# Pooling and state-space mixer layer with gated feed-forward block

A Trainium2 kernel in Tile, and a series of changes to it. Each change is traced through the code, then its result is given.

The kernel handles 256 prompt and 32 sample tokens with features on the partitions; each projection splits weights and activations into a high and a low float32r part and, except for a group narrower than 128 columns and the last tile of the down projection, sums three products in PSUM. `project` loads weights on the sync queue, splits them on ScalarE and VectorE, and hands each finished accumulator to an evacuating callback where one is passed, or else returns it to the caller. Convolutions, gates, state updates and norms run on VectorE, ScalarE and GpSimd from tagged SBUF slots, while PSUM is divided into five `acc` and three `aux` slots. The per-token factors of the gated, mixer-output and feed-forward norms come from matmuls against `ones` over squared activations. Data dependencies are tracked automatically, and `keep_in_program_order`, `issue_after` and priorities fix the remaining order where the code asks for it.

## The inputs

The reference program's inputs, by name, type and shape:

~~~text
x_prompt: float32 [1, 256, 2048]
x_sample: float32 [1, 32, 2048]
cache_pool: float32 [1, 1, 15, 1024]
state_ssd_conv: float32 [1, 1, 3, 2560]
state_ssd: float32 [1, 1, 32, 64, 128]
state_ffn_conv: float32 [1, 1, 2, 11264]
norm_mix_pre: float32 [1, 2048]
w_in: float32 [1, 2048, 5664]
w_pool: float32 [1, 4, 256, 256]
pool_scale: float32 [1, 1024]
ssd_conv_w: float32 [1, 4, 2560]
ssd_conv_b: float32 [1, 2560]
ssd_dt_bias: float32 [1, 32]
ssd_a_log: float32 [1, 32]
ssd_d: float32 [1, 32]
ssd_norm: float32 [1, 2048]
w_out: float32 [1, 3072, 2048]
norm_mix_post: float32 [1, 2048]
norm_ffn_pre: float32 [1, 2048]
w_up: float32 [1, 2048, 11264]
ffn_conv_w: float32 [1, 3, 11264]
ffn_conv_b: float32 [1, 11264]
w_down: float32 [1, 5632, 2048]
norm_ffn_post: float32 [1, 2048]
~~~

## The kernel

This version passes the check below. Parts that the changes do not touch are left out, as marked.

~~~python
from contextlib import ExitStack
import concourse.bass as bass
import concourse.tile as tile
from concourse import mybir
from concourse._compat import with_exitstack
from concourse.masks import make_identity
F32 = mybir.dt.float32
F32R = mybir.dt.float32r
AF = mybir.ActivationFunctionType
ALU = mybir.AluOpType
AX = mybir.AxisListType
PSUM = bass.MemoryType.PSUM
DRAM = bass.MemoryType.DRAM
P = 128
TC = {"schedule_with_timeline_sim": True}
D_MODEL = 2048
NP_ = 256
NS = 32
NT = NP_ + NS
D_POOL = 1024
D_SSD = 2048
CONV = 2560
HEADS = 32
D_FF = 5632
EPS = 1e-6
KD = D_MODEL // P
NX = D_SSD // P
NF = D_FF // P
NXC = CONV // P
NU = D_POOL // P
BLK = ((0, P), (P, P), (NP_, NS))
WINDOWS = (2, 4, 8, 16)
HALF = NF // 2
MW = 416
EVAC = 100
SUMS_AFTER = 2
XS_RATE = (0, 0, 1, 0, 1, 0, 1, 0)
Z_RATE = (1, 0, 1, 1, 0, 1, 1, 0)
TAIL = NT - P
# ... lines 40 to 77 left out
):
    nc = tc.nc
    act, dve, pool, pe, sp = nc.scalar, nc.vector, nc.gpsimd, nc.tensor, nc.sync
    def rows(ap):
        return ap.rearrange("o (t p) -> (o t) p", p=P)
    def rows3(ap):
        return ap.rearrange("o r (t p) -> (o r t) p", p=P)
    def rows4(ap):
        return ap.rearrange("o b r (t p) -> (o b r t) p", p=P)
    const = ctx.enter_context(tc.tile_pool(name="const", bufs=1))
    wpool = ctx.enter_context(tc.tile_pool(name="wpool", bufs=4))
    apool = ctx.enter_context(tc.tile_pool(name="apool", bufs=16))
    bpool = ctx.enter_context(tc.tile_pool(name="bpool", bufs=20))
    acc_ps = ctx.enter_context(tc.tile_pool(name="acc_ps", bufs=5, space=PSUM))
    aux_ps = ctx.enter_context(tc.tile_pool(name="aux_ps", bufs=3, space=PSUM))
    dram = ctx.enter_context(tc.tile_pool(name="dram", bufs=1, space=DRAM))
    def aux(shape, name):
        return aux_ps.tile(shape, F32, tag="aux", name=name)
    def atile(name):
        return apool.tile([P, 2, NT], F32R, tag="a", name=name)
    def btile(name):
        return bpool.tile([P, NT], F32, tag="b", name=name)
    def split_from(a, src, scale=None):
        if scale is None:
            act.activation(a[:, 0, :], src, AF.Copy)
            dve.tensor_tensor(a[:, 1, :], src, a[:, 0, :].bitcast(F32), op=ALU.subtract)
        else:
            return (
                act.activation(a[:, 0, :], src, AF.Copy, scale=scale),
                dve.scalar_tensor_tensor(
                    a[:, 1, :], src, scale, a[:, 0, :].bitcast(F32), op0=ALU.mult, op1=ALU.subtract
                ),
            )
    ahead = [0]
    def fetch_w(view, kb, nk, c0, nc_):
        raw = wpool.tile([P, nk, nc_], F32, tag="raw", name="raw")
        with tc.high_priority(offset=ahead[0]):
            sp.dma_start(out=raw, in_=view[:, kb : kb + nk, c0 : c0 + nc_])
        return raw
    def split_w(raw, kb, nk, nc_, after=()):
        out = []
        step = min(nk, 1024 // nc_)
        for k in range(0, nk, step):
            n = min(step, nk - k)
            hi = wpool.tile([P, n, nc_], F32R, tag="hi", name="whi")
            lo = wpool.tile([P, n, nc_], F32R, tag="lo", name="wlo")
            with ExitStack() as order:
                order.enter_context(tc.high_priority(offset=ahead[0]))
                for ins in after:
                    order.enter_context(tc.issue_after(ins.ins))
                act.activation(hi, raw[:, k : k + n, :], AF.Copy)
                dve.tensor_tensor(lo, raw[:, k : k + n, :], hi.bitcast(F32), op=ALU.subtract)
            out.append([(kb + k + i, hi[:, i, :], lo[:, i, :]) for i in range(n)])
        return out
    def split_narrow(raw, kb, nk, nc_, after):
        both = xin.tile([P, nk, 2, nc_], F32R, tag="both", bufs=2, name="both")
        with ExitStack() as order:
            order.enter_context(tc.high_priority(offset=ahead[0]))
            for ins in after:
                order.enter_context(tc.issue_after(ins.ins))
            act.activation(both[:, :, 0, :], raw, AF.Copy)
            dve.tensor_tensor(both[:, :, 1, :], raw, both[:, :, 0, :].bitcast(F32), op=ALU.subtract)
        return [(kb + k, both[:, k, :, :].rearrange("p r c -> p (r c)")) for k in range(nk)]
    def mm3(out, wh, wl, a, start, stop):
        pe.matmul(out, wh, a[:, 0, :], start=start, stop=False)
        pe.matmul(out, wh, a[:, 1, :], start=False, stop=False)
        pe.matmul(out, wl, a[:, 0, :], start=False, stop=stop)
    def project(view, groups, acts, ksplit, before=None, done=None, spare=(), hold=(), behind=None):
        n_all = sum(-(-w // P) for _, w in groups)
        accs = [acc_ps.tile([P, NT], F32, tag="acc", name="acc") for m in range(n_all - len(spare))]
        accs.extend(spare)
        k_first, k_last = ksplit[0][0], ksplit[-1][0] + ksplit[-1][1] - 1
        after = before(*ksplit[0]) if before else None
        for i, (kb, n) in enumerate(ksplit):
            raws = [fetch_w(view, kb, n, c0, w) for c0, w in groups]
            nxt = None
            if before and i + 1 < len(ksplit):
                nxt = before(*ksplit[i + 1])
            m0 = 0
            for raw, (c0, w) in zip(raws, groups):
                if w < P:
                    for k, both in split_narrow(raw, kb, n, w, after or ()):
                        o = accs[m0][: 2 * w, :]
                        pe.matmul(o, both, acts[k][:, 0, :], start=k == k_first, stop=False)
                        pe.matmul(o, both, acts[k][:, 1, :], start=False, stop=k == k_last)
                    continue
                parts = split_w(raw, kb, n, w, ((after or ()) if m0 else ()) + (hold if i else ()))
                for q, part in enumerate(parts):
                    for m in range(w // P):
                        c = slice(m * P, (m + 1) * P)
                        with ExitStack() as order:
                            if behind and part[-1][0] == k_last and m0 + m > SUMS_AFTER:
                                order.enter_context(tc.issue_after(behind[-1].ins))
                            for k, hi, lo in part:
                                mm3(accs[m0 + m], hi[:, c], lo[:, c], acts[k], k == k_first, k == k_last)
                        if done and i + 1 == len(ksplit) and q + 1 == len(parts):
                            done(m0 + m, accs[m0 + m])
                m0 += w // P
            after = nxt
        return accs
    def blocks_out(d, t, src, pool_):
        s = pool_.tile([P, NT], F32, tag="blocks", bufs=1, name="blocks")
        dve.transpose(s, src)
        dv = d[:, t * P : (t + 1) * P].rearrange("(j r) (i f) -> i r j f", r=32, f=32)
        for i in range(4):
            sp.dma_start(out=dv[i], in_=s[32 * i : 32 * (i + 1), :].rearrange("r (j f) -> r j f", f=32))
    K16 = [(0, 8), (8, 8)]
    ident = const.tile([P, P], F32, name="ident")
    make_identity(nc, ident)
    ones = const.tile([P, P], F32, name="ones")
    pool.memset(ones, 1.0)
    tri = const.tile([P, P], F32, name="tri")
# ... lines 190 to 192 left out
    eps_t = const.tile([P, 1], F32, name="eps_t")
    pool.memset(eps_t, EPS)
    warm = const.tile([P, 1], F32, name="warm")
    tc.keep_in_program_order(act.activation(warm, eps_t, AF.Copy))
    rec = const.tile([P, 16], F32, name="rec")
    for t in range(16):
        pool.memset(rec[:, t : t + 1], 1.0 / (t + 1))
    scan_one = const.tile([HEADS, NT], F32, name="scan_one")
# ... lines 201 to 203 left out
    sel = const.tile([HEADS, 2], F32, name="sel")
    pick = const.tile([HEADS, NX], F32, name="pick")
# ... lines 206 to 208 left out
    sel64 = const.tile([HEADS, 2, 64], F32, name="sel64")
    dve.tensor_copy(sel64, sel.unsqueeze(2).broadcast_to([HEADS, 2, 64]))
    NE = 4
    ebuf = []
    for i in range(NE):
        e = const.tile([P, 326], F32, name=f"ebuf{i}")
# ... lines 215 to 217 left out
    xin = start.enter_context(tc.tile_pool(name="xin", bufs=1))
    g0_in = xin.tile([KD, P], F32, name="g0_in")
    act.dma_start(out=g0_in, in_=rows(norm_mix_pre))
    pb_in = xin.tile([108, P], F32, name="pb_in")
# ... lines 222 to 225 left out
    xt = xin.tile([P, 2, D_MODEL], F32, name="xt")
    xs_ = xin.tile([NS, D_MODEL], F32, name="xs_")
    xpv = x_prompt.rearrange("o (b p) d -> p (o b) d", p=P)
    pa_in = xin.tile([124, P], F32, name="pa_in")
# ... lines 230 to 233 left out
    pc_in = xin.tile([120, P], F32, name="pc_in")
    pool.dma_start(out=pc_in, in_=rows4(cache_pool))
    hp = const.tile([HEADS, 3], F32, name="hp")
    for i, v in enumerate((ssd_dt_bias, ssd_a_log, ssd_d)):
        pool.dma_start(out=hp[:, i : i + 1], in_=v.rearrange("o h -> h o"))
    pf_in = xin.tile([NF * 2, 6, P], F32, name="pf_in")
# ... lines 240 to 244 left out
    def columns(src, n, name):
        o = const.tile([P, n], F32, name=name)
        p_ = aux([P, n], "pt")
        pe.transpose(p_, src, ident[:n, :n])
        dve.tensor_copy(o, p_)
        return o
    g_mix_pre = columns(g0_in, KD, "g0")
    xn = []
    xT = xin.tile([P, KD, NT], F32, name="xT")
    xT_d = dram.tile([P, KD, NT], F32, name="xT_d")
    def input_tiles(kb, n):
        c = slice(kb * P, (kb + n) * P)
        sp.dma_start(out=xt[:, :, c], in_=xpv[:, :, c])
# ... lines 258 to 270 left out
    def parameters():
# ... lines 272 to 276 left out
        pah = const.tile([P, 100], F32, name="pah")
        act.activation(pah, pa[:, 0:100], AF.Copy, scale=0.5)
        p_scale = pa[:, 100:108]
        g_ssd = const.tile([P, NX], F32, name="g_ssd")
        act.activation(g_ssd, pa[:, 108:124], AF.Copy, scale=0.5)
        pc = columns(pc_in, 120, "pc")
        pf = const.tile([P, 6, NF * 2], F32, name="pf")
# ... lines 284 to 289 left out
    prm = []
    def first_in(kb, n):
        if kb == 12:
            prm.extend(parameters())
        return input_tiles(kb, n)
    win = w_in.rearrange("o (k p) c -> p (o k) c", p=P)
    O_Z, O_X = D_POOL, D_POOL + D_SSD
    O_B, O_C, O_DT = O_X + D_SSD, O_X + D_SSD + 256, O_X + CONV
# ... lines 298 to 301 left out
    ssum = xin.tile([P, 3], F32, name="ssum")
    pool.memset(ssum, 1.0)
    junk = xin.tile([P, D_MODEL], F32, name="junk")
# ... lines 305 to 307 left out
    rs = xin.tile([P, 3], F32, name="rs")
# ... lines 309 to 315 left out
    rstd = const.tile([P, NT], F32, tag="spread", bufs=3, name="rstd")
# ... lines 317 to 320 left out
    mp = mixer.enter_context(tc.tile_pool(name="mixer", bufs=1))
    sc_stage = const.tile([P, 2, 3, NXC], F32, name="sc_stage")
    np_stage = const.tile([P, 2, 15, NU], F32, name="np_stage")
# ... lines 324 to 328 left out
    def conv_in(i, p_):
        e = ebuf[n_conv[0] % NE]
        n_conv[0] += 1
        with tc.high_priority(offset=EVAC):
            dve.tensor_tensor(e[:, 3:259], p_[:, :NP_], rstd[:, :NP_], op=ALU.mult)
            dve.tensor_tensor(e[:, 262:294], p_[:, NP_:], rstd[:, NP_:], op=ALU.mult)
        pool.tensor_copy(e[:, 259:262], hist_c[:, :, i])
        return e
    def conv_out(i, e, out):
# ... lines 338 to 340 left out
        c = mp.tile([P, 291], F32, tag="conv", bufs=2, name="conv")
# ... lines 342 to 346 left out
        th = mp.tile([P, 291], F32, tag="tanh", bufs=2, name="tanh")
# ... lines 348 to 350 left out
    v = mp.tile([HEADS, NT], F32, tag="z", bufs=4, name="v")
    dve.tensor_tensor(v, first[4][:HEADS, :], rstd[:HEADS, :], op=ALU.mult)
    v_lo = mp.tile([HEADS, NT], F32, tag="sq", bufs=2, name="v_lo")
# ... lines 354 to 358 left out
    def htile(name, n=NT, tag=None):
        return mp.tile([HEADS, n], F32, tag=tag or name, name=name, bufs={"z": 4}.get(tag, 2) if tag else 1)
# ... lines 361 to 384 left out
    g = mp.tile([HEADS, 4, MW], F32, tag="m", bufs=2, name="g")[:, 0, :]
# ... lines 386 to 394 left out
    g_d = dram.tile([HEADS, MW], F32, name="g_d")
# ... lines 396 to 400 left out
    tok = mp.tile([P, 3, 2, HEADS], F32, name="tok")
    tokd = const.tile([P, 3, HEADS], F32, name="tokd")
# ... lines 403 to 416 left out
    dcol = const.tile([P, 2 * NX], F32, name="dcol")
# ... lines 418 to 423 left out
    b_d = dram.tile([NT, 2 * P], F32, name="b_d")
    cbt = mp.tile([P, 2, MW], F32, name="cbt")
# ... lines 426 to 442 left out
    def ssd_first(q):
        gb = mp.tile([P, 4, MW], F32, tag="gb", bufs=2, name="gb")
        sp.dma_start(out=gb, in_=g_d[4 * q : 4 * q + 4, :].unsqueeze(0).broadcast_to([P, 4, MW]))
        h0 = mp.tile([P, 2 * P], F32, tag="h0", bufs=2, name="h0")
# ... lines 447 to 451 left out
        h0t = mp.tile([P, 2, P], F32, tag="h0t", bufs=2, name="h0t")
        dve.transpose(h0t.rearrange("p i c -> p (i c)"), h0)
        ce = mp.tile([P, 4, NS], F32, tag="ce", bufs=2, name="ce")
# ... lines 455 to 458 left out
    def ssd_quad(q):
# ... lines 460 to 463 left out
        xk = mp.tile([P, 3, 2 * P], F32, tag="xk", bufs=1, name="xk")
# ... lines 465 to 467 left out
        xw = mp.tile([P, 3, 2 * P], F32, tag="xw", bufs=2, name="xw")
# ... lines 469 to 472 left out
        m = mp.tile([P, 4, MW], F32, tag="m", bufs=2, name="m")
# ... lines 474 to 502 left out
        for i in range(2):
            t = 2 * q + i
            dve.scalar_tensor_tensor(xs[t], xs[t], dcol[:, t : t + 1], ys[i], op0=ALU.mult, op1=ALU.add)
    def token_sums(p_, sq, first_, last_, pin=False):
        for b, o in enumerate((0, P, NT - P)):
            ins = pe.matmul(
                p_[:, b : b + 1], sq[:, o : o + P], ones[:, 0:1],
                start=first_ and b == 0, stop=last_ and b == 2, skip_group_check=True,
            )
            if pin:
                tc.keep_in_program_order(ins)
    def token_rstd(p_, scale, name):
        o = const.tile([P, 3], F32, tag="trs", bufs=2, name=name)
        act.activation(o, p_[:, 0:3], AF.Sqrt, bias=eps_t, scale=scale)
        dve.reciprocal(o, o)
        return o
    sums_at = []
    def spread(rs, name, pin=False, out=None):
        p_ = aux([P, NT], name) if out is None else out
        for b, (o, n) in enumerate(BLK):
            ins = pe.matmul(
                p_[:, o : o + n], rs[:, b : b + 1].broadcast_to([P, P]), ident[:, P - n :], start=True, stop=True
            )
            if pin:
                tc.keep_in_program_order(ins)
        return p_
    def rstd_all(sq, scale, name, pin=False):
        p_ = aux([P, NT], "psum_t")
        ins = pe.matmul(p_, ones, sq, start=True, stop=True)
        if pin:
            tc.keep_in_program_order(ins)
            sums_at.append(ins)
        with tc.high_priority(offset=800 if pin else 0):
            o = const.tile([P, NT], F32, tag="spread", bufs=3, name=name)
            act.activation(o, p_, AF.Sqrt, bias=eps_t, scale=scale)
            dve.reciprocal(o, o)
        return o
    def copy_out(p_, pool_, name):
        o = pool_.tile([P, NT], F32, tag="spread", bufs=3, name=name)
        act.activation(o, p_, AF.Copy)
        return o
    def sq_add(accum, src, pool_, first_):
        if first_:
            act.activation(accum, src, AF.Square)
        else:
            q = pool_.tile([P, NT], F32, tag="sq", bufs=2, name="sq")
            act.activation(q, src, AF.Square)
            pool.tensor_tensor(accum, accum, q, op=ALU.add)
    gsum = [mp.tile([P, NT], F32, tag="gsum", bufs=2, name="gsum") for _ in range(2)]
    zs = {}
    def gate_in(t, p_):
        z = mp.tile([P, NT], F32, tag="z", bufs=4, name="z")
        with tc.high_priority(offset=EVAC):
            dve.tensor_tensor(z, p_, rstd, op=ALU.mult)
        zs[t] = z
    def gate_silu(t):
        th = mp.tile([P, NT], F32, tag="tanh", bufs=2, name="tanh_z")
        act.activation(th, zs[t], AF.Tanh, scale=0.5)
        dve.scalar_tensor_tensor(zs[t], th, 1.0, zs[t], op0=ALU.add, op1=ALU.mult)
    def gate_mul(t):
        dve.tensor_tensor(xs[t], xs[t], zs[t], op=ALU.mult)
        sq_add(gsum[t // 8], xs[t], mp, t % 8 == 0)
    def xs_evac(i, ps):
        for j in range(2):
            xs_in[2 * i + j] = conv_in(2 * i + j, ps[j])
    def xs_conv(i):
        for j in range(2):
            o = btile("xs")
            conv_out(2 * i + j, xs_in[2 * i + j], o)
            blocks_out(xs_d, 2 * i + j, o, mp)
            xs.append(o)
    xs_d = dram.tile([NT, D_SSD], F32, name="xs_d")
# ... lines 575 to 579 left out
    def run_quads(n):
        for _ in range(n):
            if quads and 2 * quads[0] + 1 < len(xs):
                done[0] = 2 * quads[0] + 1
                ssd_quad(quads.pop(0))
    def run_gates():
        while gates and gates[0] in zs and gates[0] <= done[0]:
            gate_mul(gates.pop(0))
# ... lines 588 to 592 left out
    for i in range(NX // 2):
# ... lines 594 to 596 left out
        if i == 0:
            xs_conv(NX // 2 - 1)
        run_quads(Z_RATE[i])
        for j in range(2):
            gate_silu(2 * i + j)
        run_gates()
        if i == 4:
            assert gates[0] >= 8
            rg.append(rstd_all(gsum[0], 0.25 / 1024, "rg0"))
        if i > 4:
            for t in range(3 * i - 15, min(8, 3 * i - 12)):
                dve.tensor_tensor(xs[t], xs[t], rg[0], op=ALU.mult)
    run_quads(NX)
    run_gates()
    assert not gates and not quads
    def state_out(stage, n, outs, pool_):
        for s in range(2):
            p_ = aux([n, P], "pso")
            pe.transpose(p_, stage[:, s, :], ident)
            o = pool_.tile([P, P], F32, tag="so", bufs=2, name="so")
            act.activation(o[:n, :], p_, AF.Copy)
            sp.dma_start(out=outs[s], in_=o[:n, :])
    ups = [project(win, [(768, 256)], xn, K16)]
    rg.append(rstd_all(gsum[1], 0.25 / 1024, "rg1"))
    mixer.close()
    outp = ExitStack()
    op_ = outp.enter_context(tc.tile_pool(name="outp", bufs=1))
    ubuf = []
    for i in range(4):
        e = op_.tile([P, 350], F32, name=f"ubuf{i}")
        pool.memset(e, 0.0)
        ubuf.append(e)
    uin = {}
    mix = [None] * (NU + NX)
    n_u = [0]
    u_of = {}
    def pool_in(i, p_):
        u = u_of[i] = ubuf[n_u[0] % 4]
        n_u[0] += 1
        with tc.high_priority(offset=EVAC):
            dve.tensor_tensor(u[:, 15:271], p_[:, :NP_], rstd[:, :NP_], op=ALU.mult)
            dve.tensor_tensor(u[:, 286:318], p_[:, NP_:], rstd[:, NP_:], op=ALU.mult)
        pool.tensor_copy(u[:, 271:286], hist_u[:, :, i])
    def pool_tile(i):
        u = u_of[i]
        w = WINDOWS[i // 2]
        pool.tensor_copy(
            np_stage[:, :, :, i], u[:, 256:350].rearrange("p (s c) -> p s c", c=47)[:, :, 0:15]
        )
        cur, k = u, 1
        while k < w:
            s = op_.tile([P, 318], F32, tag="win", bufs=3, name="win")
            dve.tensor_tensor(s[:, 2 * k - 1 :], cur[:, 2 * k - 1 : 318], cur[:, k - 1 : 318 - k], op=ALU.add)
            cur, k = s, 2 * k
        dve.scalar_tensor_tensor(
            cur[:, 15 : 14 + w], cur[:, 15 : 14 + w], float(w), rec[:, : w - 1], op0=ALU.mult, op1=ALU.mult
        )
        d = op_.tile([P, NT], F32, tag="dpool", bufs=2, name="dpool")
        dve.scalar_tensor_tensor(d[:, :NP_], cur[:, 15:271], 1.0 / w, u[:, 15:271], op0=ALU.mult, op1=ALU.subtract)
        dve.scalar_tensor_tensor(d[:, NP_:], cur[:, 286:318], 1.0 / w, u[:, 286:318], op0=ALU.mult, op1=ALU.subtract)
        a = op_.tile([P, 2, NT], F32R, tag="du", bufs=4, name="du")
        split_from(a, d)
        uin[i] = a
    wpv = w_pool.rearrange("o g (k p) c -> p (o g k) c", p=P)
    def pool_group(i):
        raw = fetch_w(wpv, 2 * i, 2, 0, 256)
        wq = split_w(raw, 0, 2, 256)[0]
        for j in range(2):
            o = acc_ps.tile([P, NT], F32, tag="acc", name="acc")
            c = slice(j * P, (j + 1) * P)
            for k, hi, lo in wq:
                mm3(o, hi[:, c], lo[:, c], uin[2 * i + k], k == 0, k == 1)
            a = op_.tile([P, 2, NT], F32R, name=f"mixp{2 * i + j}")
            split_from(a, o, p_scale[:, 2 * i + j : 2 * i + j + 1])
            mix[2 * i + j] = a
    for n, i in enumerate((3, 2, 1, 0)):
        ps = ups.pop() if n == 0 else project(win, [(256 * i, 256)], xn, K16)
        for j in range(2):
            pool_in(2 * i + j, ps[j])
        if n:
            pool_tile(2 * i + 2)
            pool_tile(2 * i + 3)
            pool_group(i + 1)
            for t in range(5 + 3 * n, min(8 + 3 * n, NX)):
                tc.keep_in_program_order(dve.tensor_tensor(xs[t], xs[t], rg[1], op=ALU.mult))
    for t in range(NX):
        a = atile("mixs")
        split_from(a, xs[t], g_ssd[:, t : t + 1])
        mix[NU + t] = a
        if t == 3:
# ... lines 687 to 689 left out
    xT = op_.tile([P, KD, NT], F32, name="xT2")
    x1 = []
    msum = op_.tile([P, NT], F32, name="msum")
    p_m = aux([P, 4], "psum_m")
    tc.keep_in_program_order(act.activation(warm, eps_t, AF.Sqrt))
    last_sq = []
    def mix_out(p_):
        m = len(x1)
        o = btile("mg")
        if m < KD - 2:
            sq_add(msum, p_, op_, m == 0)
        else:
            q = op_.tile([P, NT], F32, name=f"msq{m}")
            with tc.high_priority(offset=400):
                act.activation(q, p_, AF.Square)
            last_sq.append(q)
        if m == KD - 1:
            for i, q in enumerate(last_sq):
                if i:
                    state_mm(LATE, *late_in[0], pin=True)
                token_sums(p_m, q, False, i == 1, pin=True)
        act.activation(o, p_, AF.Copy, scale=g_mix_post[:, m : m + 1])
        x1.append(o)
    btok = op_.tile([P, 2, 3, P], F32, name="btok")
    for gi in range(2):
        c = slice(gi * P, (gi + 1) * P)
        sp.dma_start(out=btok[:, gi, 0:2, :], in_=b_d[:NP_, c].rearrange("(b p) c -> p b c", p=P))
        pool.memset(btok[: P - NS, gi, 2, :], 0.0)
        sp.dma_start(out=btok[P - NS :, gi, 2, :], in_=b_d[NP_:, c])
    def state_in(t, spare=False):
        if spare:
            xw, a = btile("xw_p"), btile("xw_s")
            xp, xq, h = xw[:, : 2 * P], a[:, :P], a[:, P : 2 * P]
        else:
            a = op_.tile([P, 2, NT], F32R, tag="du", bufs=4, name="xw")
            a = a.rearrange("p r c -> p (r c)").bitcast(F32)
            xp, xq, h = a[:, : 2 * P], a[:, 2 * P : 3 * P], a[:, 3 * P : 4 * P]
        c = slice(t * P, (t + 1) * P)
        w = tokd[:, :, 2 * t : 2 * t + 2]
        pool.dma_start(out=xp.rearrange("p (b c) -> p b c", b=2), in_=xs_d[:NP_, c].rearrange("(b p) c -> p b c", p=P))
        pool.dma_start(out=xq, in_=xs_d[TAIL:, c])
        pool.dma_start(out=h, in_=h0v[:, t, :])
        for x_, w_, n in ((xp, w[:, 0:2, :], 2), (xq, w[:, 2:3, :], 1)) if spare else ((a[:, : 3 * P], w, 3),):
            o = x_.rearrange("p (b r q) -> p b r q", b=n, r=2)
            dve.tensor_tensor(o, o, w_.unsqueeze(3).broadcast_to([P, n, 2, 64]), op=ALU.mult)
        dve.tensor_scalar(h, h, dcol[:, NX + t : NX + t + 1], None, op0=ALU.mult)
        return xp, xq, h
    def state_mm(t, xp, xq, h, pin=False):
        gi = t // 8
        st = acc_ps.tile([P, 2, P], F32, tag="acc", name="pst")
        for o, x_, b in ((0, xp[:, :P], 0), (0, xp[:, P:], 1), (1, xq, 2)):
            ins = pe.matmul(st[:, o, :], x_, btok[:, gi, b, :], start=b != 1, stop=b != 0)
            if pin:
                tc.keep_in_program_order(ins)
        ho = op_.tile([P, 318], F32, tag="win", bufs=3, name="ho")[:, : 2 * P].rearrange("p (r c) -> p r c", r=2)
        act.activation(ho, st, AF.Copy)
        pool.tensor_tensor(ho[:, 1, :], ho[:, 1, :], h, op=ALU.add)
        sp.dma_start(out=hpv[:, t, :], in_=ho[:, 0, :])
        sp.dma_start(out=hsv[:, t, :], in_=ho[:, 1, :])
    LATE = NX - 6
    late_in = []
    def mix_before(g):
        def hook(kb, n):
            if g == 0 and kb == 0:
                pool_group(0)
            if g == 7 and kb == 0:
                token_sums(p_m, msum, True, False)
        return hook
    for grp in ((0, 1), (2,), (3,), (4,), (5,), (6,), (7,)):
        project(
# ... lines 760 to 762 left out
        if grp[0] < 6:
            for t in range(LATE * (grp[0] - 2) // 4, LATE * (grp[0] - 1) // 4) if grp[0] else ():
                state_mm(t, *state_in(t))
        elif grp[0] == 6:
            late_in[:] = [state_in(t, t >= LATE + 4) for t in range(LATE, NX)]
        if grp[0] == 0:
            sp.dma_start(out=xT, in_=xT_d)
            state_out(sc_stage.rearrange("p s r t -> p s (r t)"), 60, (rows4(new_sconv_p), rows4(new_sconv_s)), op_)
            state_out(np_stage.rearrange("p s r t -> p s (r t)"), 120, (rows4(new_pool_p), rows4(new_pool_s)), op_)
    rm_t = token_rstd(p_m, 1.0 / D_MODEL, "rm")
    for t in range(LATE + 1, LATE + 2):
        state_mm(t, *late_in[t - LATE], pin=True)
    rm_p = spread(rm_t, "rm", pin=True)
    for t in range(LATE + 2, NX):
        state_mm(t, *late_in[t - LATE], pin=True)
    up_acc = [aux([P, NT], "acc_x") for _ in range(2)]
    hn = []
    late = []
    xsum = op_.tile([P, NT], F32, name="xsum")
    squares = {}
    for s in range(KD + 2):
        if s == 2:
            rm = copy_out(rm_p, const, "rm_")
        if s < KD:
            tc.keep_in_program_order(dve.tensor_tensor(x1[s], x1[s], rm_p if s < 3 else rm, op=ALU.mult))
            tc.keep_in_program_order(dve.tensor_tensor(x1[s], x1[s], xT[:, s, :], op=ALU.add))
        if 0 <= s - 1 < KD:
# ... lines 790 to 795 left out
            )
            tc.keep_in_program_order(lo)
            if t == 0:
                late.extend((hi, lo))
            q = xsum if t == 0 else op_.tile([P, NT], F32, tag="sq", bufs=2, name="sq")
            act.activation(q, x1[t], AF.Square)
            squares[t] = q
            hn.append(a)
        if 0 < s - 2:
            tc.keep_in_program_order(dve.tensor_tensor(xsum, xsum, squares.pop(s - 2), op=ALU.add))
    norm_2 = []
    x1d = dram.tile([NT, D_MODEL], F32, name="x1d")
    outp.close()
    ffn = ExitStack()
    fp = ffn.enter_context(tc.tile_pool(name="ffn", bufs=1))
    wuv = w_up.rearrange("o (k p) c -> p (o k) c", p=P)
    wdv = w_down.rearrange("o (k p) c -> p (o k) c", p=P)
    fc_stage = fp.tile([P, 2, 2, 2 * NF], F32, name="fc_stage")
    nconv = [0]
    def fconv(i, p_):
        e = ebuf[nconv[0] % NE]
        nconv[0] += 1
        pool.tensor_copy(e[:, 258:260], pf[:, 4:6, i])
        r2 = norm_2[0]
        with tc.high_priority(offset=EVAC):
            dve.tensor_tensor(e[:, 2:258], p_[:, :NP_], r2[:, :NP_], op=ALU.mult)
            dve.tensor_tensor(e[:, 260:292], p_[:, NP_:], r2[:, NP_:], op=ALU.mult)
        pool.tensor_copy(
            fc_stage[:, :, :, i], e[:, 256:324].rearrange("p (s c) -> p s c", c=34)[:, :, 0:2]
        )
        c = fp.tile([P, 290], F32, tag="fc", bufs=6, name="fc")
        act.activation(c, e[:, 0:290], AF.Identity, bias=pf[:, 3, i : i + 1], scale=pf[:, 0, i : i + 1])
        for r_ in range(1, 3):
            dve.scalar_tensor_tensor(c, e[:, r_ : r_ + 290], pf[:, r_, i : i + 1], c, op0=ALU.mult, op1=ALU.add)
        return c
    f = []
    def finish_pair(cg, cv):
        act.activation(cg, cg, AF.Silu)
        fr = fp.tile([P, NT], F32, tag="fr", bufs=2, name="fr")
        dve.tensor_tensor(fr[:, :NP_], cg[:, :NP_], cv[:, :NP_], op=ALU.mult)
        dve.tensor_tensor(fr[:, NP_:], cg[:, 258:], cv[:, 258:], op=ALU.mult)
        a = fp.tile([P, 2, NT], F32R, tag="fa", bufs=23, name="fa")
        split_from(a, fr)
        f.append(a)
    conv_ = {}
    def up(tiles, spare=()):
        each = [(kind, j0 + i) for kind, j0, n in tiles for i in range(n)]
        waiting = []
        def out(m, p_):
            waiting.append((each[m], p_))
            if not norm_2 and m == SUMS_AFTER:
                norm_2.append(rstd_all(xsum, 1.0 / D_MODEL, "r2", pin=True))
            while norm_2 and waiting:
                (kind, j), p_ = waiting.pop(0)
                conv_[kind, j] = fconv(kind * NF + j, p_)
        project(
            wuv, [(kind * D_FF + j * P, n * P) for kind, j, n in tiles], hn,
            [(0, 4), (4, 4), (8, 4), (12, 4)] if spare else K16, done=out, spare=spare,
            hold=tuple(late) if spare else (), behind=sums_at if spare else None,
        )
    def up_half(lo_, hi_):
        for j in range(lo_, hi_, 2):
            if j == 0:
                up(((0, 0, 2), (1, 0, 2), (0, 2, 2), (1, 2, 1)), up_acc)
            else:
                if j != 2:
                    up(((0, j, 2),))
                up(((1, j, 2),) if j != 2 else ((1, 3, 1),))
                for t in range(j - 2, j) if j <= KD else ():
                    blocks_out(x1d, t, x1[t], fp)
            for q in range(j, j + 2):
                finish_pair(conv_.pop((0, q)), conv_.pop((1, q)))
# ... lines 868 to 875 left out
    for s, o_ in enumerate((new_fconv_p, new_fconv_s)):
# ... lines 877 to 879 left out
        so = fp.tile([2 * NF, 2, P], F32, tag="fso", bufs=1, name="fso")
# ... lines 881 to 883 left out
    fsum = fp.tile([P, NT], F32, tag="fc", bufs=6, name="fsum")
    tc.keep_in_program_order(act.activation(warm, eps_t, AF.Sqrt))
    xr = []
    for q in range(4):
        for b in range(2):
            t = apool.tile([P, 512], F32, tag="a", name="xr")
            sp.dma_start(out=t, in_=x1d[b * P : (b + 1) * P, 512 * q : 512 * (q + 1)])
            xr.append(t)
    xr_s = apool.tile([P, 512], F32, tag="a", name="xr_s")
    for q in range(4):
        sp.dma_start(out=xr_s[NS * q : NS * (q + 1), :], in_=x1d[NP_:NT, 512 * q : 512 * (q + 1)])
    ft = [apool.tile([P, 512], F32, tag="a", name="ft") for _ in range(6)]
    ft += [bpool.tile([P, NT], F32, tag="b", name="ft3") for _ in range(2)]
    ft_s = apool.tile([P, 512], F32, tag="a", name="ft_s")
    p_f = aux([P, 4], "psum_f")
    fd = dram.tile([NT, D_MODEL], F32, name="fd")
    pin = tc.keep_in_program_order
    def to_tokens(t):
        blocks_out(fd, t, part[t], fp)
        q, n = t // 4, (t % 4 + 1) * P
        if t % 4 == 3 or t == KD - 3:
            c = slice(512 * q, 512 * q + n)
            for b in range(2):
                sp.dma_start(out=ft[2 * q + b][:, :n], in_=fd[b * P : (b + 1) * P, c])
            sp.dma_start(out=ft_s[NS * q : NS * (q + 1), :n], in_=fd[NP_:NT, c])
    def first_sums(sq, first_):
        pin(pe.matmul(p_f[:, 0:1], sq[:, :P], ones[:, 0:1], start=first_, stop=not first_, skip_group_check=True))
    def other_sums(sq, first_):
        pin(pe.matmul(p_f[:, 1:2], sq[:, P:NP_], ones[:, 0:1], start=False, stop=False, skip_group_check=True))
        for q in range(4):
            pin(pe.matmul(
                p_f[NS * q : NS * q + NS, 2:3], sq[:, NP_:], ones[:, 0:1],
                start=False, stop=not first_ and q == 3, skip_group_check=True,
            ))
    def factors(c, name):
        o = const.tile([P, 3], F32, tag="trs", bufs=2, name=name)[:, c]
        pin(act.activation(o, p_f[:, c], AF.Sqrt, bias=eps_t, scale=1.0 / D_MODEL))
        pin(dve.reciprocal(o, o))
        return o
    def down_out(t, p_):
        dve.tensor_tensor(part[t], part[t], p_, op=ALU.add)
        sq_add(fsum, part[t], fp, t == 0)
        act.activation(part[t], part[t], AF.Copy, scale=g_ffn_post[:, t : t + 1])
    n_tok = [0]
    for m in range(0, KD - 2, 2):
        def hook(kb, n):
            if m and kb == 16:
                while n_tok[0] < m:
                    to_tokens(n_tok[0])
                    n_tok[0] += 1
# ... lines 934 to 937 left out
    A, B = KD - 2, KD - 1
    K22 = [(0, 8), (8, 8), (16, 6)]
    raws = [fetch_w(wdv[:, HALF:, :], kb, n, A * P, 256) for kb, n in K22]
    def one_tile(t):
        out = []
        for (kb, n), raw in zip(K22, raws):
            out += split_w(raw[:, :, (t - A) * P : (t - A + 1) * P], kb, n, P)[0]
        return out
    p_a = acc_ps.tile([P, NT], F32, tag="acc", name="acc")
    for k, hi, lo in one_tile(A):
        if k == 8:
            to_tokens(KD - 4)
            to_tokens(KD - 3)
        mm3(p_a, hi, lo, f2[k], k == 0, k == HALF - 1)
    wb = one_tile(B)
    last = [acc_ps.tile([P, 4 * P], F32, tag="acc", name="pft") for b in range(2)] + [aux([P, 2 * P], "pft")]
    p_b = [acc_ps.tile([P, 2, n], F32, tag="acc", name="acc") for n in (NT - P, P)]
    p_c = [aux([P, NT - P], "acc_c"), aux([P, P], "acc_c")]
    def tile_out(t, c, p_, sq):
        with tc.high_priority(offset=400):
            dve.tensor_tensor(part[t][:, c], part[t][:, c], p_, op=ALU.add)
            act.activation(sq[:, c], part[t][:, c], AF.Square)
            act.activation(part[t][:, c], part[t][:, c], AF.Copy, scale=g_ffn_post[:, t : t + 1])
    def turn(t, b):
        c = slice((t - A) * P, (t - A + 1) * P)
        if b == 2:
            pin(pe.matmul(last[2][P - NS :, c], part[t][:, NP_:], ident, start=True, stop=True))
        else:
            pin(pe.transpose(last[b][:, 2 * P + c.start : 2 * P + c.stop], part[t][:, b * P : (b + 1) * P], ident))
    def last_mm(r, k, hi, lo, c):
        if k == HALF - 1:
            for i, (w, x) in enumerate(((hi, 0), (hi, 1), (lo, 0))):
                pin(pe.matmul(p_c[r], w, f2[k][:, x, c], start=not i, stop=i == 2))
            return
        o, end = p_b[r], k == HALF - 2
        pin(pe.matmul(o, hi, f2[k][:, :, c], start=k == 0, stop=end, skip_group_check=True))
        pin(pe.matmul(o[:, 0, :], lo, f2[k][:, 0, c], start=False, stop=end, skip_group_check=True))
    def add_to(t, c, p_):
        return pin(dve.tensor_tensor(part[t][:, c], part[t][:, c], p_, op=ALU.add))
    sq = {t: fp.tile([P, NT], F32, tag="fr", bufs=2, name="fsq") for t in (A, B)}
    tile_out(A, slice(0, NT), p_a, sq[A])
    dve.tensor_tensor(fsum, fsum, sq[A], op=ALU.add)
    C1, C0 = slice(P, NT), slice(0, P)
    for k, hi, lo in wb:
        last_mm(0, k, hi, lo, C1)
        if k == 8:
            first_sums(fsum, True)
            other_sums(fsum, True)
            for b in range(3):
                turn(A, b)
            for b in range(2):
                act.activation(last[b][:, : 2 * P], ft[6 + b][:, : 2 * P], AF.Copy)
    for x in range(2):
        add_to(B, C1, p_b[0][:, x, :])
    tile_out(B, C1, p_c[0], sq[B])
    for k, hi, lo in wb:
        last_mm(1, k, hi, lo, C0)
        if k == 5:
            other_sums(sq[B], False)
            rf = factors(slice(1, 3), "rf1")
        if k == 8:
            turn(B, 1)
            turn(B, 2)
            act.activation(ft_s[P - NS :, 2 * P :], last[2][P - NS :, :], AF.Copy)
    def y_out(q, b, rf):
        x = xr[2 * q + b]
        pin(dve.scalar_tensor_tensor(x, ft[2 * q + b] if q < 3 else last[b], rf, x, op0=ALU.mult, op1=ALU.add))
        pin(sp.dma_start(out=y_prompt[0][b * P : (b + 1) * P, 512 * q : 512 * (q + 1)], in_=x))
    for q in range(3):
        y_out(q, 1, rf[:, 0:1])
    pin(dve.scalar_tensor_tensor(xr_s, ft_s, rf[:, 1:2], xr_s, op0=ALU.mult, op1=ALU.add))
    pin(sp.dma_start(out=y_sample[0].rearrange("s (q c) -> q s c", q=4), in_=xr_s))
    for x in range(2):
        add_to(B, C0, p_b[1][:, x, :])
    add_to(B, C0, p_c[1])
    pin(act.activation(sq[B][:, C0], part[B][:, C0], AF.Square))
    y_out(3, 1, rf[:, 0:1])
    first_sums(sq[B], False)
    p_y = acc_ps.tile([P, 512], F32, tag="acc", name="py_")
    pin(pe.matmul(p_y, ident, xr[0], start=True, stop=False))
    rf = factors(slice(0, 1), "rf0")
    pin(act.activation(part[B][:, C0], part[B][:, C0], AF.Copy, scale=g_ffn_post[:, B : B + 1]))
    turn(B, 0)
    diag = fp.tile([P, P], F32, tag="fc", bufs=6, name="diag")
    pin(act.activation(diag, ident, AF.Copy, scale=rf[:, 0:1]))
    pin(pe.matmul(p_y, diag, ft[0], start=False, stop=True))
    pin(act.activation(xr[0], p_y, AF.Copy))
    y_out(1, 0, rf[:, 0:1])
    y_out(2, 0, rf[:, 0:1])
    pin(sp.dma_start(out=y_prompt[0][0:P, 0:512], in_=xr[0]))
    y_out(3, 0, rf[:, 0:1])
    ffn.close()
_INS = [
# ... lines 1031 to 1035 left out
_OUTS = [
# ... lines 1037 to 1039 left out
def kernel(**inputs):
# ... lines 1041 to 1045 left out
    for name in _INS:
        a = _np.ascontiguousarray(inputs[name])
        arrays[f"in_{name}"] = a
        args.append(nc.dram_tensor(f"in_{name}", a.shape, mybir.dt.from_np(a.dtype), kind="ExternalInput").ap())
    for i, shape in enumerate(_OUTS):
        args.append(nc.dram_tensor(f"out_{i}", shape, F32, kind="ExternalOutput").ap())
# ... lines 1052 to 1056 left out
~~~

## The check

Each version is built for the chip and then run in the instruction-level simulator with its race detector on. The run must end, and the outputs must be finite and agree with the reference within bounds. A version can fail by a data race (a PSUM bank conflict among them), a semaphore race, a deadlock, NaN or inf, wrong values, a read of memory that it has not written, or a refusal by the build. The simulator fills memory that was never written with NaN and refuses most reads of bytes that still belong to an earlier tile. Tile gives a tile its slot at its first write; tiles of one tag take their slots in the order in which the code first writes them, while other ready work may be reordered; a deadlock over slots is found when the kernel is built.

## Change 1, to the kernel above

~~~diff
--- before.py
+++ after.py
@@ -602,7 +602,7 @@
         run_gates()
         if i == 4:
             assert gates[0] >= 8
-            rg.append(rstd_all(gsum[0], 0.25 / 1024, "rg0"))
+            rg.append(copy_out(rstd_all(gsum[0], 0.25 / 1024, "rg0"), const, "rg0_"))
         if i > 4:
             for t in range(3 * i - 15, min(8, 3 * i - 12)):
                 dve.tensor_tensor(xs[t], xs[t], rg[0], op=ALU.mult)
@@ -617,7 +617,7 @@
             act.activation(o[:n, :], p_, AF.Copy)
             sp.dma_start(out=outs[s], in_=o[:n, :])
     ups = [project(win, [(768, 256)], xn, K16)]
-    rg.append(rstd_all(gsum[1], 0.25 / 1024, "rg1"))
+    rg.append(copy_out(rstd_all(gsum[1], 0.25 / 1024, "rg1"), const, "rg1_"))
     mixer.close()
     outp = ExitStack()
     op_ = outp.enter_context(tc.tile_pool(name="outp", bufs=1))
@@ -673,12 +673,12 @@
         ps = ups.pop() if n == 0 else project(win, [(256 * i, 256)], xn, K16)
         for j in range(2):
             pool_in(2 * i + j, ps[j])
+        for t in range(8 + 2 * n, 10 + 2 * n):
+            dve.tensor_tensor(xs[t], xs[t], rg[1], op=ALU.mult)
         if n:
             pool_tile(2 * i + 2)
             pool_tile(2 * i + 3)
             pool_group(i + 1)
-            for t in range(5 + 3 * n, min(8 + 3 * n, NX)):
-                tc.keep_in_program_order(dve.tensor_tensor(xs[t], xs[t], rg[1], op=ALU.mult))
     for t in range(NX):
         a = atile("mixs")
         split_from(a, xs[t], g_ssd[:, t : t + 1])
@@ -705,8 +705,6 @@
             last_sq.append(q)
         if m == KD - 1:
             for i, q in enumerate(last_sq):
-                if i:
-                    state_mm(LATE, *late_in[0], pin=True)
                 token_sums(p_m, q, False, i == 1, pin=True)
         act.activation(o, p_, AF.Copy, scale=g_mix_post[:, m : m + 1])
         x1.append(o)
@@ -764,13 +762,13 @@
             for t in range(LATE * (grp[0] - 2) // 4, LATE * (grp[0] - 1) // 4) if grp[0] else ():
                 state_mm(t, *state_in(t))
         elif grp[0] == 6:
-            late_in[:] = [state_in(t, t >= LATE + 4) for t in range(LATE, NX)]
+            late_in = [state_in(t, t >= LATE + 4) for t in range(LATE, NX)]
         if grp[0] == 0:
             sp.dma_start(out=xT, in_=xT_d)
             state_out(sc_stage.rearrange("p s r t -> p s (r t)"), 60, (rows4(new_sconv_p), rows4(new_sconv_s)), op_)
             state_out(np_stage.rearrange("p s r t -> p s (r t)"), 120, (rows4(new_pool_p), rows4(new_pool_s)), op_)
     rm_t = token_rstd(p_m, 1.0 / D_MODEL, "rm")
-    for t in range(LATE + 1, LATE + 2):
+    for t in range(LATE, LATE + 2):
         state_mm(t, *late_in[t - LATE], pin=True)
     rm_p = spread(rm_t, "rm", pin=True)
     for t in range(LATE + 2, NX):
@@ -804,6 +802,14 @@
         if 0 < s - 2:
             tc.keep_in_program_order(dve.tensor_tensor(xsum, xsum, squares.pop(s - 2), op=ALU.add))
     norm_2 = []
+    def ffn_rstd():
+        if not norm_2:
+            p_r = aux([P, NT + 4], "psum_r")
+            token_sums(p_r[:, NT:], xsum, True, True)
+            with tc.high_priority(offset=800):
+                rs = token_rstd(p_r[:, NT:], 1.0 / D_MODEL, "r2")
+                norm_2.append(copy_out(spread(rs, "r2", out=p_r[:, :NT]), const, "r2_"))
+        return norm_2[0]
     x1d = dram.tile([NT, D_MODEL], F32, name="x1d")
     outp.close()
     ffn = ExitStack()
~~~

The change copies `rg0` and `rg1` through `copy_out`, respaces the `rg[1]` products, moves `state_mm(LATE, ...)` out of `mix_out` to after `rm_t`, and adds an uncalled `ffn_rstd`. Two things are to be checked: whether the three `spread` slots of `const` suffice for `rstd` and every `rg` tile while still read, and whether `state_mm` runs once for each `t` on its own `late_in` entry.

`const` gives tag `"spread"` three slots. `rstd` keeps one until the last `pool_in`; `rstd_all` writes `rg0` into the second and `copy_out` writes `rg0_` into the third. Once complete, `rg0` has no reader but that copy, so its slot goes to `rg1`. `rg1_` then takes the slot of `rg0_`, whose readers are the products at `i` = 5, 6 and 7 over `t` = 0–2, 3–5 and 6–7. They are written earlier and need nothing from `rg1`, so the wait ends. The new loop covers 8–9, 10–11, 12–13 and 14–15, so each upper `xs[t]` is scaled once before `split_from`.

`LATE` is 10, and groups 2 to 5 run `state_mm` for 0–1, 2–4, 5–6 and 7–9. `late_in` is rebound to six entries in the function that also holds both closing loops, and `mix_out` no longer reads it. Those loops take `t` = 10–11 with entries 0–1 and 12–15 with entries 2–5. Entries 0–3 hold the four `"du"` slots, and no later code asks for one. All sixteen states are written once.

Verdict: it passes the check.

Result: the version passed the check.

## Change 2, on top of change 1

~~~diff
--- before.py
+++ after.py
@@ -901,7 +901,8 @@
     ft = [apool.tile([P, 512], F32, tag="a", name="ft") for _ in range(6)]
     ft += [bpool.tile([P, NT], F32, tag="b", name="ft3") for _ in range(2)]
     ft_s = apool.tile([P, 512], F32, tag="a", name="ft_s")
-    p_f = aux([P, 4], "psum_f")
+    p_f0 = aux([P, 4], "psum_f0")
+    p_f1 = aux([P, 4], "psum_f1")
     fd = dram.tile([NT, D_MODEL], F32, name="fd")
     pin = tc.keep_in_program_order
     def to_tokens(t):
@@ -913,17 +914,17 @@
                 sp.dma_start(out=ft[2 * q + b][:, :n], in_=fd[b * P : (b + 1) * P, c])
             sp.dma_start(out=ft_s[NS * q : NS * (q + 1), :n], in_=fd[NP_:NT, c])
     def first_sums(sq, first_):
-        pin(pe.matmul(p_f[:, 0:1], sq[:, :P], ones[:, 0:1], start=first_, stop=not first_, skip_group_check=True))
+        pin(pe.matmul(p_f0[:, 0:1], sq[:, :P], ones[:, 0:1], start=first_, stop=not first_, skip_group_check=True))
     def other_sums(sq, first_):
-        pin(pe.matmul(p_f[:, 1:2], sq[:, P:NP_], ones[:, 0:1], start=False, stop=False, skip_group_check=True))
+        pin(pe.matmul(p_f1[:, 0:1], sq[:, P:NP_], ones[:, 0:1], start=first_, stop=False, skip_group_check=True))
         for q in range(4):
             pin(pe.matmul(
-                p_f[NS * q : NS * q + NS, 2:3], sq[:, NP_:], ones[:, 0:1],
+                p_f1[NS * q : NS * q + NS, 1:2], sq[:, NP_:], ones[:, 0:1],
                 start=False, stop=not first_ and q == 3, skip_group_check=True,
             ))
-    def factors(c, name):
-        o = const.tile([P, 3], F32, tag="trs", bufs=2, name=name)[:, c]
-        pin(act.activation(o, p_f[:, c], AF.Sqrt, bias=eps_t, scale=1.0 / D_MODEL))
+    def factors(p_, n, name):
+        o = const.tile([P, 3], F32, tag="trs", bufs=2, name=name)[:, :n]
+        pin(act.activation(o, p_[:, 0:n], AF.Sqrt, bias=eps_t, scale=1.0 / D_MODEL))
         pin(dve.reciprocal(o, o))
         return o
     def down_out(t, p_):
@@ -958,7 +959,6 @@
     wb = one_tile(B)
     last = [acc_ps.tile([P, 4 * P], F32, tag="acc", name="pft") for b in range(2)] + [aux([P, 2 * P], "pft")]
     p_b = [acc_ps.tile([P, 2, n], F32, tag="acc", name="acc") for n in (NT - P, P)]
-    p_c = [aux([P, NT - P], "acc_c"), aux([P, P], "acc_c")]
     def tile_out(t, c, p_, sq):
         with tc.high_priority(offset=400):
             dve.tensor_tensor(part[t][:, c], part[t][:, c], p_, op=ALU.add)
@@ -970,14 +970,13 @@
             pin(pe.matmul(last[2][P - NS :, c], part[t][:, NP_:], ident, start=True, stop=True))
         else:
             pin(pe.transpose(last[b][:, 2 * P + c.start : 2 * P + c.stop], part[t][:, b * P : (b + 1) * P], ident))
-    def last_mm(r, k, hi, lo, c):
-        if k == HALF - 1:
-            for i, (w, x) in enumerate(((hi, 0), (hi, 1), (lo, 0))):
-                pin(pe.matmul(p_c[r], w, f2[k][:, x, c], start=not i, stop=i == 2))
-            return
-        o, end = p_b[r], k == HALF - 2
-        pin(pe.matmul(o, hi, f2[k][:, :, c], start=k == 0, stop=end, skip_group_check=True))
-        pin(pe.matmul(o[:, 0, :], lo, f2[k][:, 0, c], start=False, stop=end, skip_group_check=True))
+    def last_mm(o, k, hi, lo, c):
+        end = k == HALF - 1
+        for w, r in ((hi, slice(0, 2)), (lo, 0)) if not end else ((hi, 0), (hi, 1), (lo, 0)):
+            pin(pe.matmul(
+                o if r == slice(0, 2) else o[:, 0, :], w, f2[k][:, r, c],
+                start=k == 0 and w is hi, stop=end and w is lo, skip_group_check=True,
+            ))
     def add_to(t, c, p_):
         return pin(dve.tensor_tensor(part[t][:, c], part[t][:, c], p_, op=ALU.add))
     sq = {t: fp.tile([P, NT], F32, tag="fr", bufs=2, name="fsq") for t in (A, B)}
@@ -985,7 +984,7 @@
     dve.tensor_tensor(fsum, fsum, sq[A], op=ALU.add)
     C1, C0 = slice(P, NT), slice(0, P)
     for k, hi, lo in wb:
-        last_mm(0, k, hi, lo, C1)
+        last_mm(p_b[0], k, hi, lo, C1)
         if k == 8:
             first_sums(fsum, True)
             other_sums(fsum, True)
@@ -993,15 +992,14 @@
                 turn(A, b)
             for b in range(2):
                 act.activation(last[b][:, : 2 * P], ft[6 + b][:, : 2 * P], AF.Copy)
-    for x in range(2):
-        add_to(B, C1, p_b[0][:, x, :])
-    tile_out(B, C1, p_c[0], sq[B])
+    add_to(B, C1, p_b[0][:, 1, :])
+    tile_out(B, C1, p_b[0][:, 0, :], sq[B])
     for k, hi, lo in wb:
-        last_mm(1, k, hi, lo, C0)
-        if k == 5:
+        last_mm(p_b[1], k, hi, lo, C0)
+        if k == 3:
             other_sums(sq[B], False)
-            rf = factors(slice(1, 3), "rf1")
-        if k == 8:
+            rf = factors(p_f1, 2, "rf1")
+        if k == 6:
             turn(B, 1)
             turn(B, 2)
             act.activation(ft_s[P - NS :, 2 * P :], last[2][P - NS :, :], AF.Copy)
@@ -1013,19 +1011,18 @@
         y_out(q, 1, rf[:, 0:1])
     pin(dve.scalar_tensor_tensor(xr_s, ft_s, rf[:, 1:2], xr_s, op0=ALU.mult, op1=ALU.add))
     pin(sp.dma_start(out=y_sample[0].rearrange("s (q c) -> q s c", q=4), in_=xr_s))
-    for x in range(2):
-        add_to(B, C0, p_b[1][:, x, :])
-    add_to(B, C0, p_c[1])
+    add_to(B, C0, p_b[1][:, 1, :])
+    add_to(B, C0, p_b[1][:, 0, :])
     pin(act.activation(sq[B][:, C0], part[B][:, C0], AF.Square))
+    pin(act.activation(part[B][:, C0], part[B][:, C0], AF.Copy, scale=g_ffn_post[:, B : B + 1]))
     y_out(3, 1, rf[:, 0:1])
     first_sums(sq[B], False)
     p_y = acc_ps.tile([P, 512], F32, tag="acc", name="py_")
     pin(pe.matmul(p_y, ident, xr[0], start=True, stop=False))
-    rf = factors(slice(0, 1), "rf0")
-    pin(act.activation(part[B][:, C0], part[B][:, C0], AF.Copy, scale=g_ffn_post[:, B : B + 1]))
     turn(B, 0)
+    rf = factors(p_f0, 1, "rf0")
     diag = fp.tile([P, P], F32, tag="fc", bufs=6, name="diag")
-    pin(act.activation(diag, ident, AF.Copy, scale=rf[:, 0:1]))
+    pin(dve.tensor_scalar(diag, ident, rf[:, 0:1], None, op0=ALU.mult))
     pin(pe.matmul(p_y, diag, ft[0], start=False, stop=True))
     pin(act.activation(xr[0], p_y, AF.Copy))
     y_out(1, 0, rf[:, 0:1])
~~~

The change splits `p_f` into `p_f0` and `p_f1`, folds the `p_c` products into `p_b`, and reorders the closing steps. Two things are to be checked: whether `start=first_` on `p_f1[:, 0:1]` leaves column 1 to hold only its own sums, and whether `last_mm` adds each product once into `p_b`, with both halves started only at `k == 0`.

`other_sums(fsum, True)` first runs the `p_f1[:, 0:1]` matmul over all 128 partitions with `start=True`. The Trainium skill's page "PSUM — Partial Sum Buffer" says that such a matmul clears the written bits of the whole bank in each quadrant it writes. The four matmuls into column 1, one per 32 partitions, have `start=False` and find clear bits, so they overwrite. The call on `sq[B]` has no start and adds to both columns. Column 0 serves tokens 128–255 and column 1 the samples, as `rf[:, 0:1]` and `rf[:, 1:2]` are used. `p_f0`, `p_f1` and `last[2]` fill exactly three `aux` slots.

In `last_mm`, `k` = 0 starts once, with `hi` over both halves of `o`; `lo` then adds to half 0. For `k` up to 20, half 0 gains `hi` and `lo` times the high activations and half 1 gains `hi` times the low ones. At `k` = 21 all three products go to half 0 without a start. `add_to` takes half 1; `tile_out`, or the second `add_to`, takes half 0. Each Square reads `part[B]` after both additions and before its scaling.

Verdict: it passes the check.

Result: the version passed the check.

## Change 3, on top of change 1

~~~diff
--- before.py
+++ after.py
@@ -602,7 +602,7 @@
         run_gates()
         if i == 4:
             assert gates[0] >= 8
-            rg.append(copy_out(rstd_all(gsum[0], 0.25 / 1024, "rg0"), const, "rg0_"))
+            rg.append(rstd_all(gsum[0], 0.25 / 1024, "rg0"))
         if i > 4:
             for t in range(3 * i - 15, min(8, 3 * i - 12)):
                 dve.tensor_tensor(xs[t], xs[t], rg[0], op=ALU.mult)
@@ -617,7 +617,7 @@
             act.activation(o[:n, :], p_, AF.Copy)
             sp.dma_start(out=outs[s], in_=o[:n, :])
     ups = [project(win, [(768, 256)], xn, K16)]
-    rg.append(copy_out(rstd_all(gsum[1], 0.25 / 1024, "rg1"), const, "rg1_"))
+    rg.append(rstd_all(gsum[1], 0.25 / 1024, "rg1"))
     mixer.close()
     outp = ExitStack()
     op_ = outp.enter_context(tc.tile_pool(name="outp", bufs=1))
@@ -673,12 +673,12 @@
         ps = ups.pop() if n == 0 else project(win, [(256 * i, 256)], xn, K16)
         for j in range(2):
             pool_in(2 * i + j, ps[j])
-        for t in range(8 + 2 * n, 10 + 2 * n):
-            dve.tensor_tensor(xs[t], xs[t], rg[1], op=ALU.mult)
         if n:
             pool_tile(2 * i + 2)
             pool_tile(2 * i + 3)
             pool_group(i + 1)
+            for t in range(5 + 3 * n, min(8 + 3 * n, NX)):
+                tc.keep_in_program_order(dve.tensor_tensor(xs[t], xs[t], rg[1], op=ALU.mult))
     for t in range(NX):
         a = atile("mixs")
         split_from(a, xs[t], g_ssd[:, t : t + 1])
@@ -705,6 +705,8 @@
             last_sq.append(q)
         if m == KD - 1:
             for i, q in enumerate(last_sq):
+                if i:
+                    state_mm(LATE, *late_in[0], pin=True)
                 token_sums(p_m, q, False, i == 1, pin=True)
         act.activation(o, p_, AF.Copy, scale=g_mix_post[:, m : m + 1])
         x1.append(o)
~~~

The change drops the `copy_out` of `rg0` and `rg1`, restores the earlier `rg[1]` products, and puts `state_mm(LATE, ...)` back into `mix_out`, keeping the later loop from `LATE`. Two things are to be checked: whether both `state_mm` calls for `LATE` read intact `late_in[0]` tiles and leave the same `hpv` and `hsv` data, and whether `mix_out` sees the `late_in` bound at `grp[0] == 6`.

`state_in` fills and scales `xp`, `xq` and `h`; `state_mm` only reads them, since its addition writes `ho[:, 1, :]`. With `LATE` = 10, `late_in[0]` sits in one of four `"du"` slots. Entries 0–3 take all four, no later code asks for that tag, and the slot is not released before the last reader. Both calls for `t` = 10 therefore read the same bytes with the same `btok`, each into its own `pst` and `ho` tile. Their stores to `hpv[:, t, :]` and `hsv[:, t, :]` carry equal data, and write-after-write dependencies are tracked, so the second store follows the first and leaves what it put there. The other late states, 11 to 15, are each run once.

`late_in = []` and the list built at `grp[0] == 6` bind one variable of the enclosing function. `mix_out` assigns nothing to that name, so it looks the variable up when called. `m == KD - 1` is met in the last group, after six entries are bound, and `late_in[0]` exists. Without the copies, `rstd`, `rg0` and `rg1` fit three `"spread"` slots, and the `rg[1]` products cover 8–10, 11–13 and 14–15 once.

Verdict: it passes the check.

Result: the version passed the check.

## Change 4, to the kernel above

~~~diff
--- before.py
+++ after.py
@@ -677,8 +677,6 @@
             pool_tile(2 * i + 2)
             pool_tile(2 * i + 3)
             pool_group(i + 1)
-            for t in range(5 + 3 * n, min(8 + 3 * n, NX)):
-                tc.keep_in_program_order(dve.tensor_tensor(xs[t], xs[t], rg[1], op=ALU.mult))
     for t in range(NX):
         a = atile("mixs")
         split_from(a, xs[t], g_ssd[:, t : t + 1])
@@ -705,8 +703,6 @@
             last_sq.append(q)
         if m == KD - 1:
             for i, q in enumerate(last_sq):
-                if i:
-                    state_mm(LATE, *late_in[0], pin=True)
                 token_sums(p_m, q, False, i == 1, pin=True)
         act.activation(o, p_, AF.Copy, scale=g_mix_post[:, m : m + 1])
         x1.append(o)
~~~

The change deletes the loop that multiplies `xs[t]` by `rg[1]` and the `state_mm(LATE, ...)` call inside `mix_out`. Two things are to be checked: whether `xs[8]` to `xs[15]` carry the `rg[1]` factor when `split_from` reads them, and whether `state_mm` runs for every `t` below `NX`, so that all of `hpv` and `hsv` is written.

`rg[0]` multiplies `xs[0]` to `xs[7]` in the gate loop. The deleted loop held the printed products with `rg[1]`, over `t` = 8–10, 11–13 and 14–15. `split_from(a, xs[t], g_ssd[:, t : t + 1])` applies only the weight column, so the upper eight tiles enter the mixer output without their norm factor. The values stay finite but are wrong, and this fault reaches the prompt and sample outputs through every later stage.

`LATE` is `NX - 6`, that is 10. Groups 2 to 5 call `state_mm` for 0–1, 2–4, 5–6 and 7–9. After `rm_t`, `range(LATE + 1, LATE + 2)` gives 11 only, and the next loop gives 12–15. The deleted call was the one for `t` = 10. `state_in(10)` still loads and scales `late_in[0]`, but nothing multiplies or stores it.

The slices `hpv[:, 10, :]` and `hsv[:, 10, :]`, heads 20 and 21, are never written: 128 by 128 elements in each state output. Unwritten memory is NaN, so these outputs are not finite. The missing `rg[1]` factor alone would leave finite numbers, so the NaN comes from the missing state.

Verdict: it produces NaN or inf.

Result: the version produced NaN or inf.

~~~text
output 0 (1, 256, 2048): relative error 1.998e-01 (under 2e-2 is asked for); farthest at (0, 0, 584): 1.2936640977859497 for -1.6721190214157104
output 1 (1, 32, 2048): relative error 1.766e-01 (under 2e-2 is asked for); farthest at (0, 23, 305): -0.3906756639480591 for 1.0019493103027344
output 2 (1, 1, 15, 1024): relative error 2.935e-06 (under 2e-2 is asked for); farthest at (0, 0, 7, 355): 3.787914514541626 for 3.78794527053833
output 3 (1, 1, 15, 1024): relative error 2.571e-06 (under 2e-2 is asked for); farthest at (0, 0, 1, 648): 3.2350354194641113 for 3.2350549697875977
output 4 (1, 1, 3, 2560): relative error 1.955e-06 (under 2e-2 is asked for); farthest at (0, 0, 2, 320): -2.4395370483398438 for -2.4395501613616943
[cut]
~~~
